# A change to a kernel

A Trainium2 kernel in raw Bass. Each change is traced through the code before it is run; then its result is given, and at the end why.

## The inputs

From the reference program:

~~~python
D_MODEL = 1024
BATCH = 1
SEQ = 1024
DEPTH = 2
GRID_W = 64
CTX_LEN = 256
N_EVEN = (DEPTH + 1) // 2
N_ODD = DEPTH // 2
MOD_CHUNKS = 6
EPS = 1e-6
CHUNK = 128
GMLP_GROUP_W = 128
D_GMLP = D_MODEL // 2
GMLP_GROUPS = D_GMLP // GMLP_GROUP_W
FOURIER_GROUP_W = 128
D_FOURIER = D_MODEL // 2
FOURIER_GROUPS = D_FOURIER // FOURIER_GROUP_W
EVEN_IN = 2 * D_GMLP + D_FOURIER
EVEN_MIX = D_GMLP + D_FOURIER
HEAD_DIM = 64
N_HEADS = (D_MODEL // 2) // HEAD_DIM
N_KV_HEADS = 2
Q_PER_KV = N_HEADS // N_KV_HEADS
WINDOW = 128
ATT_BLOCK = 128
AXIS_DIM = HEAD_DIM // 2
ROPE_BASE = 10000.0
D_CONV = D_MODEL // 2
CONV_WIDTH = 3
Q_W = N_HEADS * HEAD_DIM
KV_W = N_KV_HEADS * HEAD_DIM
ODD_SPLITS = (Q_W, Q_W + KV_W, Q_W + 2 * KV_W, Q_W + 2 * KV_W + D_CONV, Q_W + 2 * KV_W + 2 * D_CONV)
ODD_IN = Q_W + 2 * KV_W + 3 * D_CONV
ODD_MIX = Q_W + D_CONV
N_EXPERTS = 64
TOP_K = 6
D_EXPERT = 256
D_SHARED = 256
ROUTED_SCALE = 2.5
EXPERT_BLOCK = 128
_drawn_inputs = setup_inputs
def setup_inputs(seed: int = 0) -> dict:
    key = jax.random.key(seed)
    k = jax.random.split(key, 26)
    d = D_MODEL
    def nrm(kk, shape, scale):
        return jax.random.normal(kk, shape, jnp.float32) * scale
    return {
        "x": nrm(k[0], (BATCH, SEQ, d), 1.0),
        "c": nrm(k[1], (BATCH, d), 1.0),
        "ctx": nrm(k[2], (BATCH, CTX_LEN, d), 1.0),
        "c_ctx": nrm(k[3], (d,), 1.0),
        "ada_w": nrm(k[4], (DEPTH, d, MOD_CHUNKS * d), 0.01),
        "ada_b": nrm(k[5], (DEPTH, MOD_CHUNKS * d), 0.02),
        "norm1_g": 1.0 + nrm(k[6], (DEPTH, d), 0.02),
        "norm2_g": 1.0 + nrm(k[7], (DEPTH, d), 0.02),
        "ev_w_in": nrm(k[8], (N_EVEN, d, EVEN_IN), d ** -0.5),
        "ev_w_s": nrm(k[9], (N_EVEN, GMLP_GROUPS, CHUNK, CHUNK), CHUNK ** -0.5),
        "ev_b_s": 1.0 + nrm(k[10], (N_EVEN, GMLP_GROUPS, CHUNK), 0.02),
        "ev_w_out": nrm(k[11], (N_EVEN, EVEN_MIX, d), EVEN_MIX ** -0.5),
        "od_w_in": nrm(k[12], (N_ODD, d, ODD_IN), d ** -0.5),
        "od_q_norm_g": 1.0 + nrm(k[13], (N_ODD, HEAD_DIM), 0.02),
        "od_k_norm_g": 1.0 + nrm(k[14], (N_ODD, HEAD_DIM), 0.02),
        "od_sink": nrm(k[15], (N_ODD, N_HEADS), 0.5),
        "od_conv_w": nrm(k[16], (N_ODD, CONV_WIDTH, D_CONV), CONV_WIDTH ** -0.5),
        "od_w_out": nrm(k[17], (N_ODD, ODD_MIX, d), ODD_MIX ** -0.5),
        "router_w": nrm(k[18], (DEPTH, d, N_EXPERTS), d ** -0.5),
        "router_b": nrm(k[19], (DEPTH, N_EXPERTS), 0.01),
        "exp_w_gate": nrm(k[20], (DEPTH, N_EXPERTS, d, D_EXPERT), d ** -0.5),
        "exp_w_up": nrm(k[21], (DEPTH, N_EXPERTS, d, D_EXPERT), d ** -0.5),
        "exp_w_down": nrm(k[22], (DEPTH, N_EXPERTS, D_EXPERT, d), D_EXPERT ** -0.5),
        "sh_w_gate": nrm(k[23], (DEPTH, d, D_SHARED), d ** -0.5),
        "sh_w_up": nrm(k[24], (DEPTH, d, D_SHARED), d ** -0.5),
        "sh_w_down": nrm(k[25], (DEPTH, D_SHARED, d), D_SHARED ** -0.5),
    }
def setup_inputs(seed=0):
    import zlib
    import numpy as np
    out = dict(_drawn_inputs(seed))
    spreads = {}
    factors = {'ctx': 4.28,
     'c_ctx': 2.861,
     'norm1_g': 3.633,
     'ev_b_s': 5.468,
     'od_q_norm_g': 49.982,
     'od_k_norm_g': 48.606,
     'od_sink': 8.0,
     'norm2_g': 3.302}
    for name, (base, spread) in spreads.items():
        noise = np.random.default_rng([zlib.crc32(name.encode()), seed]).standard_normal(out[name].shape)
        drawn = base * np.exp(spread * noise) if base else spread * noise
        out[name] = __import__('jax').numpy.asarray(drawn.astype(out[name].dtype))
    for name, factor in factors.items():
        out[name] = (out[name] * factor).astype(out[name].dtype)
    return out
~~~

## The kernel

This version passes the check below. Parts that the changes do not touch are left out, as marked.

~~~python
from contextlib import ExitStack
import numpy as np
import concourse.bass as bass
from concourse import mybir
F32, BF16, I32, U32 = mybir.dt.float32, mybir.dt.bfloat16, mybir.dt.int32, mybir.dt.uint32
ALU = mybir.AluOpType
ACT = mybir.ActivationFunctionType
AX = mybir.AxisListType
ds = bass.ds
P = 128
D = 1024
KT = D // P
SEQ, CTX = 1024, 256
LT, CT = SEQ // P, CTX // P
NT = LT + CT
TOK = SEQ + CTX
EPS = 1e-6
HALF = D // 2
EVEN_IN = 3 * HALF
HEADS, KVH, DH = 8, 2, 64
QW, KVW = HEADS * DH, KVH * DH
ODD_IN = QW + 2 * KVW + 3 * HALF
ROPE = DH // 4
NE, TOPK, DE = 64, 6, 256
SCALE_ROUTED = 2.5
MOD = 6 * D
BANK = 512
KEYS = 3 * P + CTX
MASKED = -1e30
def blocks_bound(tokens):
    n = (tokens * TOPK + NE * (UNIT - 1) + P - 1) // P
    return n + n % 2
UNIT = P // 2
HALF_Y = TOK
NBLK = blocks_bound(TOK)
TABLE = NBLK + 4
DUMMY = 4 * TOK
SLOT = 2 * KT * DE + 2 * D
RING = 5
W_COLS = 20480
SHARED_AT = KT * D + KT * NE + 5 * D
class Machine:
    def __init__(self, nc, ctx, io):
        self.nc, self.ctx, self.io, self.sems = nc, ctx, io, {}
        def sb(name, shape, dt=F32):
            return ctx.enter_context(nc.sbuf_tensor(name, shape, dt))
        self.ht = sb("ht", [P, KT * TOK])
        self.arena = sb("arena", [P, W_COLS + KT * TOK])
        self.w = self.arena[:, 0:W_COLS]
        self.mx = self.arena[:, W_COLS:W_COLS + KT * TOK]
        self.bc = sb("bc", [P, 4 * D])
        self.gt = sb("gt", [P, 2 * D])
        self.st = sb("st", [P, 2 * D])
        self.kv = sb("kv", [P, NT * 2 * KVW])
        self.ident = sb("ident", [P, P])
        self.ones = sb("ones", [P, P], BF16)
        self.before = sb("before", [P, P], BF16)
        self.iota_e = sb("iota_e", [P, NE])
        self.iota_unit = sb("iota_unit", [P, 2])
        self.iota_rank = sb("iota_rank", [P, 2])
        self.band = sb("band", [P, 3 * P])
        self.cond = sb("cond", [P, KT, 32])
        self.ss = sb("ss", [P, NT])
        self.rstd = sb("rstd", [P, NT])
# ... lines 65 to 72 stand in the diff
            return nc.dram_tensor(name, shape, dt).ap()
        self.modrow = dram("modrow", [2, 2, MOD])
        self.xres = dram("xres", [TOK, D])
        self.h2 = dram("h2", [TOK, D])
        self.y = [dram(f"y{i}", [2 * HALF_Y, D]) for i in range(2)]
        self.slot_table = dram("slot_table", [TABLE * P, 2], I32)
        self.block_expert = dram("block_expert", [4, P], I32)
        self.stage_done = self.sem("stage_done")
    def sem(self, name):
        if name not in self.sems:
            self.sems[name] = self.ctx.enter_context(self.nc.semaphore(name))
        return self.sems[name]
    def bank(self, n, cols=BANK):
        return self.ps[:, n * BANK:n * BANK + cols]
    def meet(self, eng, n):
        eng.drain().then_inc(self.stage_done, 1)
        eng.wait_ge(self.stage_done, 5 * n)
def wait_some(eng, sem, value):
    if not (isinstance(value, int) and value == 0):
        eng.wait_ge(sem, value)
def settle(eng, sem):
    eng.sem_inc(sem)
def bcast(row, parts=P):
    return row.partition_broadcast(parts)
def along(ap, axis, shape):
    return ap.unsqueeze(axis).broadcast_to(shape)
class Stage:
    def __init__(self, m):
        self.m, self.nc = m, m.nc
        self.mine = []
    def signals(self, stage, names):
        return [self.own(f"{stage}_{name}") for name in names.split()]
    def own(self, name):
        self.mine.append(self.m.sem(name))
        return self.mine[-1]
    def sync(self, sp):
        pass
    def pool(self, pool):
        pass
    def act(self, act):
        pass
    def dve(self, dve):
        pass
    def pe(self, pe):
        pass
class Setup(Stage):
    def __init__(self, m):
        super().__init__(m)
        self.made, self.loaded = self.signals("setup", "made loaded")
    def sync(self, sp):
        m, io = self.m, self.m.io
        sp.dma_start(m.st[:, 0:KT], io["c"].rearrange("o (p k) -> (o p) k", k=KT)).then_inc(self.loaded, 16)
        sp.dma_start(m.st[:, KT:2 * KT], io["c_ctx"].rearrange("(p k) -> p k", k=KT)).then_inc(self.loaded, 16)
    def act(self, act):
        m = self.m
        act.wait_ge(self.loaded, 32)
        act.wait_ge(self.made, 1)
        self.nc.scalar.activation(m.cond[:, :, 0:2].rearrange("p k c -> p c k"),
                                  m.st[:, 0:2 * KT].rearrange("p (c k) -> p c k", c=2), ACT.Silu)
    def pool(self, pool):
        m, nc = self.m, self.nc
        g = nc.gpsimd
# ... lines 135 to 140 left out
        g.iota(m.iota_unit[:, :], [[UNIT, 2]], base=0, channel_multiplier=P, allow_small_or_imprecise_dtypes=True)
# ... lines 142 to 151 left out
class Modulation(Stage):
# ... lines 153 to 156 left out
    def __init__(self, m, layer):
        super().__init__(m)
        self.product, self.rows, self.ready, self.stored = self.signals("mod", "product rows ready stored")
        self.layer = layer
# ... lines 161 to 164 left out
    def sync(self, sp):
        m, io, L = self.m, self.m.io, self.layer
        w = io["ada_w"][L].rearrange("(p k) n -> p k n", k=KT)
        for k in range(KT):
# ... lines 169 to 171 left out
            if k == 0:
                for g in range(self.GROUPS):
                    part = slice(32 * g, 32 * g + 32)
# ... lines 175 to 193 left out
    def dve(self, dve):
# ... lines 195 to 200 left out
        for g in range(self.GROUPS):
            c = slice(2 * BANK, 3 * BANK) if g % 2 == 0 else slice(0, BANK)
# ... lines 203 to 206 left out
class NormIn(Stage):
    def __init__(self, m, layer):
        super().__init__(m)
        self.mods, self.x_new, self.squared, self.varied, self.rooted = self.signals("norm", "mods x_new squared varied rooted")
        self.hready, self.transposed, self.hta, self.htd = self.signals("norm", "hready transposed hta htd")
        self.rows, self.rows_out = self.signals("in", "rows rows_out")
        self.layer = layer
# ... lines 214 to 216 left out
        if layer == 0:
# ... lines 218 to 222 left out
    def parts(self, t):
        return self.cols if self.layer == 0 or t < LT else self.cols[1:]
    def row_out(self, t, i):
        m = self.m
        if self.layer == 0:
# ... lines 228 to 230 left out
        return m.kv[:, t * 2 * KVW:(t + 1) * 2 * KVW]
# ... lines 232 to 234 left out
    def sync(self, sp):
        m, io, L = self.m, self.m.io, self.layer
# ... lines 237 to 244 left out
        for t in self.tiles:
# ... lines 246 to 249 left out
            tok = slice(t * P, (t + 1) * P)
            if L:
                src = m.xres[tok, :]
                sp.dma_start(self.yin(t), m.y[0][tok, :]).then_inc(self.xl[t % 2], 16)
                sp.dma_start(self.yin2(t), m.y[0][HALF_Y + t * P:HALF_Y + (t + 1) * P, :]).then_inc(self.xl[t % 2], 16)
            else:
                src = io["x"][0, tok, :] if t < LT else io["ctx"][0, t * P - SEQ:(t + 1) * P - SEQ, :]
            sp.dma_start(m.st[:, (t % 2) * D:(t % 2 + 1) * D], src).then_inc(self.xl[t % 2], 16)
# ... lines 258 to 265 left out
    def store_x(self, sp, t):
        m = self.m
        sp.wait_ge(self.x_new, t + 1)
        sp.dma_start(m.xres[t * P:(t + 1) * P, :],
                     m.st[:, (t % 2) * D:(t % 2 + 1) * D]).then_inc(self.xs[t % 2], 16)
# ... lines 271 to 276 left out
    def act(self, act):
        m, a = self.m, self.nc.scalar
        for t in range(NT + 2):
            if t < NT:
                x = m.st[:, (t % 2) * D:(t % 2 + 1) * D]
                if self.layer:
# ... lines 283 to 306 left out
    def dve(self, dve):
        m, v = self.m, self.nc.vector
        dve.wait_ge(self.mods, 16 * (6 if self.layer else 4))
        for t in range(NT + 1):
            if t < NT:
                x = m.st[:, (t % 2) * D:(t % 2 + 1) * D]
                c = 0 if t < LT else 1
                if self.layer:
# ... lines 315 to 362 left out
        last = te.transpose(m.ps[:, bank * BANK + k * P:bank * BANK + (k + 1) * P], by_slab[:, k, :], m.ident[:, :])
    return last
TOKEN_CHUNKS = [(0, 512), (512, 512), (1024, 256)]
class EvenProjections(Stage):
    def __init__(self, m):
        super().__init__(m)
        self.ws, self.wst, self.wst_sb, self.gelu_v, self.stats = self.signals("mix", "ws wst wst_sb gelu_v stats")
        self.std, self.vn, self.product, self.done, self.spatial = self.signals("mix", "std vn product done spatial")
        self.gated, self.bias, self.zero, self.zeroed = self.signals("mix", "gated bias zero zeroed")
    def sync(self, sp):
# ... lines 373 to 375 left out
        sp.dma_start(m.st[:, 0:512], bcast(io["ev_b_s"][0].rearrange("g p -> (g p)"))).then_inc(self.bias, 16)
        sp.wait_ge(self.zero, 1)
        for y in m.y:
            for r in range(HALF_Y, 2 * HALF_Y, P):
# ... lines 380 to 429 left out
    def dve(self, dve):
# ... lines 431 to 452 left out
        bias = m.st[:, 0:512].rearrange("p (g n) -> p g n", g=4)
        for t in range(NT):
            tmp = m.st[:, 512 + (t % 2) * 512:1024 + (t % 2) * 512].rearrange("p (g n) -> p g n", g=4)
# ... lines 456 to 460 left out
class Fourier(Stage):
    H = SEQ // 2
    def __init__(self, m):
        super().__init__(m)
        self.tables, self.channel, self.spread_a, self.spread_d, self.cosine = self.signals("mix", "tables channel spread_a spread_d cosine")
        self.sine, self.sin_sb, self.folded, self.ctx_sum, self.ctx_out = self.signals("mix", "sine sin_sb folded ctx_sum ctx_out")
# ... lines 467 to 515 left out
    def act(self, act):
# ... lines 517 to 520 left out
        for g in range(4):
# ... lines 522 to 524 left out
            a.copy(m.st[:, (g % 2) * 512:(g % 2 + 1) * 512], m.bank(3 * (g % 2) + 1)).then_inc(self.sin_sb, 1)
# ... lines 526 to 528 left out
    def dve(self, dve):
# ... lines 530 to 533 left out
        for g in range(4):
            out = m.mx[:, (4 + g) * TOK:(4 + g) * TOK + SEQ]
            cosines, sines = m.bank(3 * (g % 2)), m.st[:, (g % 2) * 512:(g % 2 + 1) * 512]
# ... lines 537 to 541 left out
class SideModulation:
# ... lines 543 to 547 left out
    def __init__(self, m, own, layer):
        self.m, self.nc, self.layer = m, m.nc, layer
# ... lines 550 to 555 left out
    def row(self):
        return self.m.kv[:, self.ROW_AT:self.ROW_AT + 3 * BANK]
    def gain(self):
        return self.m.w[:, self.GAIN_AT:self.GAIN_AT + BANK]
    def pool(self, pool):
        m, io, L, g = self.m, self.m.io, self.layer, self.nc.gpsimd
        bias = io["ada_b"][L].rearrange("(q g n) -> g q n", q=3, g=4)
        w = io["ada_w"][L].rearrange("(p k) n -> p k n", k=KT)
        for i in range(self.STEPS):
# ... lines 565 to 568 left out
            if i == 0:
                for s in range(4):
                    part = slice(32 * s, 32 * s + 32)
# ... lines 572 to 592 left out
    def take(self, dve, q):
# ... lines 594 to 601 left out
        half = slice(64, 128) if q == 0 else slice(0, 64)
        dve.wait_ge(self.evacuated, q + 1)
        last = v.scalar_tensor_tensor(part[half, :], part[half, :], 1.0, self.gain()[half, :], ALU.add, ALU.mult)
        if q == 2:
            last.then_inc(self.ready, 1)
class MixOut(Stage):
    def __init__(self, m, layer, tiles):
        super().__init__(m)
        self.mods, self.x_new, self.squared, self.varied, self.rooted = self.signals("norm", "mods x_new squared varied rooted")
        self.hready, self.transposed, self.hta, self.htd = self.signals("norm", "hready transposed hta htd")
        self.wl, self.product, self.gated_y, self.logit, self.logit_out = self.signals("out", "wl product gated_y logit logit_out")
        self.layer, self.tiles = layer, tiles
# ... lines 614 to 616 left out
        self.side = SideModulation(m, self.own, 1) if layer == 0 else None
# ... lines 618 to 632 left out
    def x(self, t):
        return self.m.st[:, (t % 2) * D:(t % 2 + 1) * D]
    def load_weights(self, sp):
        m, io, L = self.m, self.m.io, self.layer
# ... lines 637 to 647 left out
    def prefetch_shared(self, sp):
        m, io, L = self.m, self.m.io, self.layer
        for part in expert_parts(m, SHARED_AT, io["sh_w_gate"][L], io["sh_w_up"][L], io["sh_w_down"][L]):
            sp.dma_start(*part).then_inc(self.shared_w, 16)
    def sync(self, sp):
        m, io, L = self.m, self.m.io, self.layer
# ... lines 654 to 661 left out
        for t in range(n + 1):
            if t < n:
                tok = slice(t * P, (t + 1) * P)
# ... lines 665 to 672 left out
            if t >= 1:
                u = t - 1
                tok = slice(u * P, (u + 1) * P)
# ... lines 676 to 742 left out
    def pe(self, pe):
        m, te = self.m, self.nc.tensor
        n = self.tiles
        pe.wait_ge(self.wl, 64 if self.layer else 32)
# ... lines 747 to 777 left out
class OddProjections(Stage):
# ... lines 779 to 784 left out
    def __init__(self, m):
        super().__init__(m)
        self.tables, self.means, self.std, self.product, self.gin_out = self.signals("mix", "tables means std product gin_out")
        self.z_out, self.out_done = self.signals("mix", "z_out out_done")
# ... lines 789 to 819 left out
    def act(self, act):
# ... lines 821 to 824 left out
        for i in range(4):
            for half in range(2):
# ... lines 827 to 830 left out
                a.copy(m.st[:, half * BANK:(half + 1) * BANK], m.bank(n % 8)).then_inc(self.gin_out, 1)
    def dve(self, dve):
        m, v = self.m, self.nc.vector
        zc, yc, gin = m.gt[:, 0:SEQ + 2], m.st[:, D:2 * D], m.st[:, 0:D]
        v.memset(m.gt[:, 0:SEQ + 2], 0.0)
        q = m.mx[:, 0:LT * QW].rearrange("p (h d) -> p h d", d=DH)
        k = m.kv[:, :].rearrange("p (t c) -> p t c", t=NT)[:, :, 0:KVW].rearrange("p t (h d) -> p t h d", d=DH)
# ... lines 838 to 864 left out
    def turn(self, dve, t):
# ... lines 866 to 868 left out
        for src, dst, heads, tmp in (
                (m.mx[:, t * QW:(t + 1) * QW], m.bc[:, t * QW:(t + 1) * QW], HEADS, m.w[:, self.QTMP_AT:20480]),
                (m.kv[:, t * 2 * KVW:t * 2 * KVW + KVW], m.kv[:, t * 2 * KVW:t * 2 * KVW + KVW], KVH,
# ... lines 872 to 886 left out
        for i, (src, dst, c, s, a, b, c1, d) in enumerate(jobs):
# ... lines 888 to 893 left out
            for g in range(KVH):
                h = slice(g * n, (g + 1) * n)
                v.tensor_tensor(pairs[:, g, :, :, 0, :], a[:, h], b[:, h], ALU.subtract)
                v.tensor_tensor(pairs[:, g, :, :, 1, :], c1[:, h], d[:, h], ALU.add)
    def conv(self, dve, i, zc, yc, gin):
# ... lines 899 to 914 left out
        for half in range(2):
            n = 6 * i + 4 + half
            dve.wait_ge(self.product, n + 1)
            c = slice(half * BANK, (half + 1) * BANK)
            v.tensor_tensor(m.mx[:, (4 + i) * TOK + half * BANK:(4 + i) * TOK + (half + 1) * BANK], yc[:, c],
                            m.bank(n % 8), ALU.mult).then_inc(self.out_done, 1)
class Attention(Stage):
# ... lines 922 to 931 left out
    def __init__(self, m):
        super().__init__(m)
        self.sink, self.sink_neg, self.kt_made, self.keys_sb, self.q_t = self.signals("mix", "sink sink_neg kt_made keys_sb q_t")
        self.q_sb, self.scored, self.band_out, self.ctx_out, self.maxed = self.signals("mix", "q_sb scored band_out ctx_out maxed")
        self.exped, self.den, self.diag_made, self.turned, self.pt_a = self.signals("mix", "exped den diag_made turned pt_a")
        self.pt_d, self.product, self.r_made, self.r_sb, self.o_out = self.signals("mix", "pt_d product r_made r_sb o_out")
# ... lines 938 to 989 left out
    def pe(self, pe):
# ... lines 991 to 996 left out
        def score(i):
            t, j = divmod(i, 4)
            n, first = self.band_width(t), self.key_tiles(t)[0]
            lhs = [self.qt(t)[h * DH:(h + 1) * DH, j, :] for h in range(KVH)]
            for h in range(KVH):
                te.matmul(m.bank(h, n), lhs[h], self.kt(h, first, n), start=True, stop=True)
# ... lines 1003 to 1016 left out
        def p_v(t):
# ... lines 1018 to 1024 left out
            for c, u in enumerate(keys):
                for h in range(KVH):
                    last = te.matmul(m.bank(6)[h * DH:(h + 1) * DH, :], m.kv[:, u * 2 * KVW + KVW + h * DH:u * 2 * KVW + KVW + (h + 1) * DH],
# ... lines 1028 to 1036 left out
        for t in range(NT):
            last = te.transpose(m.ps[:, t * P:(t + 1) * P], m.kv[:, t * 2 * KVW:t * 2 * KVW + KVW], m.ident[:, :])
# ... lines 1039 to 1073 left out
        bank = self.m.bank(4 + n % 2, len(part) * P).rearrange("p (c n) -> p c n", n=P)
# ... lines 1075 to 1117 left out
    def dve(self, dve):
# ... lines 1119 to 1131 left out
        for s in range(self.UNITS + 2):
            t, j = divmod(s, 4)
            if s < self.UNITS:
                n = self.band_width(t)
                at = P if t == 0 else 0
# ... lines 1137 to 1139 left out
                v.scalar_tensor_tensor(x[:, :, 0:n], m.ps[:, 0:2 * BANK].rearrange("p (h c) -> p h c", h=2)[:, :, 0:n],
                                       DH ** -0.5, along(mask[:, at:at + n], 1, [P, 2, n]), ALU.mult, ALU.add).then_inc(self.band_out, 1)
# ... lines 1142 to 1167 left out
class Route(Stage):
# ... lines 1169 to 1176 left out
    def __init__(self, m, layer, tiles, experts):
        super().__init__(m)
        self.shared_w, self.bias, self.gate_up, self.silu_done, self.h_made = self.signals("route", "shared_w bias gate_up silu_done h_made")
        self.h_t, self.ht_sb, self.down, self.y_sb, self.sig = self.signals("route", "h_t ht_sb down y_sb sig")
        self.mask, self.ranked, self.default_made, self.default_stored, self.placed = self.signals("route", "mask ranked default_made default_stored placed")
        self.table, self.expert_out, self.regs_in = self.signals("route", "table expert_out regs_in")
        self.ys = [self.own(f"route_y{i}") for i in range(2)]
        self.scattered = m.sem(f"route_scattered_{layer}")
        self.layer, self.n, self.experts = layer, tiles, experts
    def gt(self, at, n):
        return self.m.gt[:, at:at + n]
    def table_rows(self):
        return self.m.slot_table.rearrange("(p b) c -> p (b c)", b=TABLE)
    def sync(self, sp):
        m, io, L, n = self.m, self.m.io, self.layer, self.n
        sp.dma_start(self.gt(self.BIAS, NE), bcast(io["router_b"][L])).then_inc(self.bias, 16)
        sp.wait_ge(self.default_made, 1)
        sp.dma_start(self.table_rows(), m.slots[:, :, :].rearrange("p b c -> p (b c)")).then_inc(self.default_stored, 16)
        for s in self.experts.wl:
            sp.sem_inc(s)
        for t in range(n):
            sp.wait_ge(self.y_sb, t + 1)
            sp.dma_start(m.y[L][t * P:(t + 1) * P, :], m.bc[:, (t % 2) * D:(t % 2 + 1) * D]).then_inc(self.ys[t % 2], 16)
            if t == 3:
                sp.wait_ge(self.placed, 1)
                for c in range(4):
                    sp.dma_start(m.block_expert[c:c + 1, :].rearrange("o b -> b o"),
                                 self.gt(self.UNITS_I + c, 1).bitcast(I32)).then_inc(self.expert_out, 16)
# ... lines 1205 to 1210 left out
        sp.dma_start(m.slots[:, :, :].rearrange("p b c -> p (b c)"), self.table_rows()).then_inc(self.table, 16)
# ... lines 1212 to 1214 left out
    def multiply(self, engine, t):
        st = self.m.st
        return engine.tensor_tensor(st[:, D + 512:D + 768], st[:, D:D + 256], st[:, D + 256:D + 512], ALU.mult)
    def pool(self, pool):
        m, g, n = self.m, self.nc.gpsimd, self.n
        g.iota(m.slots[:, :, 0], [[0, TABLE]], base=DUMMY, channel_multiplier=1)
        g.memset(m.slots[:, :, 1], 0)
        ent = self.gt(self.ENT, n * TOPK * 2).bitcast(I32).rearrange("p (i c) -> p i c", c=2)
# ... lines 1223 to 1232 left out
        for i in range(n * TOPK):
            g.indirect_dma_start(out=m.slot_table, out_offset=bass.IndirectOffsetOnAxis(
                ap=self.gt(self.DK + i, 1).bitcast(I32), axis=0), in_=ent[:, i, :], in_offset=None).then_inc(self.scattered, 16)
    def h_tile(self, t):
        return lambda k: self.m.ht[:, k * TOK + t * P:k * TOK + (t + 1) * P]
    def pe(self, pe):
        m, te, n = self.m, self.nc.tensor, self.n
        w = m.arena[:, SHARED_AT:SHARED_AT + SLOT]
        def turn_h(t):
            pe.wait_ge(self.h_made, t + 1)
            for k in range(2):
                last = te.transpose(m.bank(2)[:, k * P:(k + 1) * P], h_slab(m.st[:, D + 512:D + 768], k), m.ident[:, :])
            last.then_inc(self.h_t, 1)
        def down(t):
# ... lines 1247 to 1249 left out
            down_product(te, m, m.st[:, D + 768:D + 1024], w[:, 2 * KT * DE:], 3).then_inc(self.down, 1)
        pe.wait_ge(self.shared_w, 48)
        for t in range(n):
# ... lines 1253 to 1256 left out
            gate_up_product(te, m.bank(t % 2), self.h_tile(t), w[:, 0:2 * KT * DE]).then_inc(self.gate_up, 1)
            if t:
                down(t - 1)
# ... lines 1260 to 1262 left out
        down(n - 1)
# ... lines 1264 to 1273 left out
    def act(self, act):
# ... lines 1275 to 1277 left out
        def h_out(t):
            act.wait_ge(self.h_t, t + 1)
            if t:
                act.wait_ge(self.down, t)
            a.copy(m.st[:, D + 768:D + 1024], m.bank(2, 256)).then_inc(self.ht_sb, 1)
        def y_out(t):
            act.wait_ge(self.down, t + 1)
            if t >= 2:
                act.wait_ge(self.ys[t % 2], 16 * (t // 2))
            a.copy(m.bc[:, (t % 2) * D:(t % 2 + 1) * D], m.ps[:, 3 * BANK:5 * BANK]).then_inc(self.y_sb, 1)
        for t in range(n):
            if t:
                h_out(t - 1)
            act.wait_ge(self.gate_up, t + 1)
            if t:
                act.wait_ge(self.h_made, t)
            a.activation(m.st[:, D:D + 256], m.bank(t % 2)[:, 0:256], ACT.Silu).then_inc(self.silu_done, 1)
            a.copy(m.st[:, D + 256:D + 512], m.bank(t % 2)[:, 256:512]).then_inc(self.silu_done, 1)
            if t:
                y_out(t - 1)
        h_out(n - 1)
        y_out(n - 1)
    def dve(self, dve):
        m, v, n = self.m, self.nc.vector, self.n
        N = n * TOPK
        mx = lambda at, k: m.mx[:, at:at + k]
# ... lines 1304 to 1334 left out
        def picked(table, at):
# ... lines 1336 to 1338 left out
            v.tensor_reduce(self.gt(at, N), product, AX.X, ALU.add)
# ... lines 1340 to 1354 left out
        cnt = self.gt(self.CNT, NE).bitcast(I32)
        pad, pend, pstart = self.gt(self.PAD, NE), self.gt(self.PEND, NE), self.gt(self.PSTART, NE)
        filled, incl = self.gt(self.FILLED, NE), self.gt(self.INCL, NE)
        v.tensor_scalar(cnt, counts, float(UNIT - 1), None, ALU.add)
        dve.drain()
        v.tensor_scalar(cnt, cnt, 6, 6, ALU.logical_shift_right, ALU.logical_shift_left)
# ... lines 1361 to 1374 left out
        picked(mx(self.SEL, n * NE), self.GK)
        dest, row, blk = self.gt(self.DK, N).bitcast(I32), self.gt(self.DROW, N), self.gt(self.DBLK, N).bitcast(I32)
        v.tensor_copy(dest, self.gt(self.GK, N))
        dve.drain()
        v.tensor_scalar(blk, dest, 7, None, ALU.logical_shift_right)
        dve.drain()
        v.tensor_copy(row, blk)
        dve.drain()
        v.tensor_scalar(row, row, float(1 - P * TABLE), None, ALU.mult)
        dve.drain()
        v.scalar_tensor_tensor(dest, self.gt(self.GK, N), float(TABLE), row, ALU.mult, ALU.add).then_inc(self.placed, 1)
        for t in range(self.ON_POOL, n):
            dve.wait_ge(self.silu_done, 2 * t + 2)
            dve.wait_ge(self.h_t, t)
            self.multiply(v, t).then_inc(self.h_made, 1)
    def pass_tables(self, dve, pad, pend, filled, incl):
        m, v = self.m, self.nc.vector
        below = [self.gt(self.LE + i * NE, NE) for i in range(4)]
        units, as_int = self.gt(self.UNITS, 4), self.gt(self.UNITS_I, 4).bitcast(I32)
        last, ends = self.gt(self.LASTRANK, 1), self.gt(self.LASTRANK + 1, 2).bitcast(I32)
        for i in range(2):
            v.tensor_scalar(below[i], pend, m.iota_unit[:, i:i + 1], None, ALU.is_le)
            v.tensor_scalar(below[2 + i], incl, m.iota_rank[:, i:i + 1], None, ALU.is_le)
            v.tensor_scalar(ends[:, i:i + 1], pend[:, NE - 1:NE], float(UNIT - i * P), None, ALU.add)
        v.tensor_scalar(last, incl[:, NE - 1:NE], -1.0, None, ALU.add)
        dve.drain()
        for i in range(2):
            v.tensor_tensor(below[i], below[i], filled, ALU.mult)
        v.tensor_tensor(below[3], below[3], pad, ALU.mult)
        v.tensor_scalar(m.regs[0:1, 4 * P:4 * P + 2], ends[0:1, :], 7, None, ALU.logical_shift_right)
        dve.drain()
        v.tensor_reduce(units, self.gt(self.LE, 4 * NE).rearrange("p (i e) -> p i e", e=NE), AX.X, ALU.add)
        dve.drain()
        v.tensor_scalar(units[:, 0:2], units[:, 0:2], last, None, ALU.min)
        v.tensor_scalar(units[:, 2:3], units[:, 2:3], float(NE - 1), None, ALU.min)
        v.tensor_scalar(units[:, 3:4], units[:, 3:4], float(UNIT), None, ALU.add)
        dve.drain()
        v.tensor_copy(as_int, units)
        dve.drain()
        v.tensor_scalar(as_int[:, 3:4], as_int[:, 3:4], 7, None, ALU.logical_shift_right)
        dve.drain()
def expert_parts(m, at, gate, up, down):
    n = KT * DE
    cut = lambda o, k: m.arena[:, ds(at + o, n)].rearrange("p (k n) -> p k n", k=k)
    return [(cut(0, KT), gate.rearrange("(p k) n -> p k n", k=KT)),
            (cut(n, KT), up.rearrange("(p k) n -> p k n", k=KT)),
            (cut(2 * n, 2), down.rearrange("(p k) n -> p k n", k=2))]
def gate_up_product(te, bank, tile, w):
    both = w.rearrange("p (h k n) -> p k h n", h=2, k=KT)
    for k in range(KT):
        last = te.matmul(bank.rearrange("p (h n) -> p h n", h=2), tile(k), both[:, k], start=(k == 0), stop=(k == KT - 1))
    return last
def h_slab(h, k):
    return h.rearrange("p (c k) -> p k c", k=2)[:, k, :]
def down_product(te, m, h_t, w, bank):
    down = w.rearrange("p (k n) -> p k n", k=2)
    for half in range(2):
        for k in range(2):
            last = te.matmul(m.bank(bank + half), h_t[:, k * P:(k + 1) * P], down[:, k, half * BANK:(half + 1) * BANK],
                             start=(k == 0), stop=(k == 1))
    return last
# ... lines 1436 to 1444 stand in the diff
        self.xl = [m.sem(f"moe_rows{i}_{layer}") for i in range(2)]
        self.added = m.sem(f"moe_added_{layer}")
    def load(self, sp, e, slot):
        io, L = self.m.io, self.layer
        for dst, src in expert_parts(self.m, slot * SLOT, *(
                io[f"exp_w_{s}"][L, ds(e, 1)].rearrange("o r n -> (o r) n") for s in ("gate", "up", "down"))):
            sp.dma_start(dst, src).then_inc(self.wl[slot], 16)
    def used(self, eng):
        return eng.value_load(self.m.regs[0:1, 4 * P:4 * P + 1], min_val=1, max_val=self.nblk)
    def expert(self, eng, rank):
        return eng.value_load(self.m.regs[0:1, ds(2 * P + rank, 1)], min_val=0, max_val=NE - 1)
    def rank(self, eng, unit, b):
        return eng.value_load(self.m.regs[0:1, ds(unit * P + b, 1)], min_val=0, max_val=NE - 1)
    def loaded(self, eng, rank):
        for slot in range(RING):
            eng.wait_ge(self.wl[slot], ((rank + (RING - slot)) // RING) * 48 + 1)
    def held(self, parity):
# ... lines 1462 to 1467 stand in the diff
        with eng.Fori(0, self.nblk // 2) as i:
            b = 2 * i + 1
            with eng.If(b < used):
                body(b, 1, False)
                with eng.If(b + 1 < used):
                    body(b + 1, 0, False)
        return eng.value_load(self.m.regs[0:1, 4 * P + 1:4 * P + 2], min_val=0, max_val=self.nblk - 1)
    def sync(self, sp):
        m = self.m
        def refill(rank, slot):
            passes = sp.value_load(m.regs[0:1, ds(3 * P + rank - RING, 1)], min_val=1, max_val=self.nblk)
            expert = self.expert(sp, rank)
            sp.wait_ge(self.down, passes + 1)
            self.load(sp, expert, slot)
        sp.wait_ge(self.xl[0], 64)
        for r in range(2, RING):
            self.load(sp, self.expert(sp, r), r)
        with sp.Fori(1, NE // RING) as i:
            for slot in range(RING):
                refill(RING * i + slot, slot)
        for r in range(NE // RING * RING, NE):
            refill(r, r % RING)
        for slot in range(RING):
            sp.wait_ge(self.wl[slot], 48 * ((NE - slot + RING - 1) // RING) + 1)
    def rows(self, parity):
        return self.m.bc[:, parity * D:(parity + 1) * D]
    def rows_t(self, parity):
        return self.m.bc[:, (2 + parity) * D:(3 + parity) * D]
# ... lines 1496 to 1535 stand in the diff
        settle(pool, self.pool_settled)
    def pe(self, pe):
        m, te = self.m, self.nc.tensor
        def two_units(out, lhs, first, second, start, stop):
            te.matmul(out[0:UNIT], lhs[:, 0:UNIT], first, start=start, stop=stop)
            return te.matmul(out[UNIT:P], lhs[:, UNIT:P], second, start=start, stop=stop)
        def turn_h(b):
            pe.wait_ge(self.h_made, b + 1)
            for k in range(2):
                last = two_units(m.bank(3)[:, k * P:(k + 1) * P], h_slab(m.st[:, D + 256:D + 512], k), m.ident[:, :],
                                 m.ident[:, :], True, True)
            last.then_inc(self.h_t, 1)
        def down(b, rank):
            w = (rank % RING) * SLOT
            pe.wait_ge(self.ht_sb, b + 1)
            pe.wait_ge(self.held_d, b + 1)
            wait_some(pe, self.y_a, b)
            wait_some(pe, self.y_d, b)
            ring = m.arena[:, ds(w + 2 * KT * DE, 2 * D)].rearrange("p (k n) -> p k n", k=2)
            held = self.held_down().rearrange("p (k n) -> p k n", k=2)
            for half in range(2):
                for k in range(2):
                    c = slice(half * BANK, (half + 1) * BANK)
                    last = two_units(m.bank(4 + half), m.st[:, D + 512 + k * P:D + 512 + (k + 1) * P],
                                     ring[:, k, c], held[:, k, c], k == 0, k == 1)
            last.then_inc(self.down, 1)
        pe.sem_inc(self.down)
        def body(b, parity, first):
            if not first:
                turn_h(b - 1)
            rank = self.rank(pe, 0, b)
            self.loaded(pe, rank)
            pe.wait_ge(self.held_gu, b + 1)
            pe.wait_ge(self.x_t, b + 1)
            w = (rank % RING) * SLOT
            ring = m.arena[:, ds(w, 2 * KT * DE)].rearrange("p (h k n) -> p k h n", h=2, k=KT)
            held = self.held(parity).rearrange("p (h k n) -> p k h n", h=2, k=KT)
            out = m.bank(0).rearrange("p (h n) -> p h n", h=2)
            for k in range(KT):
                last = two_units(out, self.rows_t(parity)[:, k * P:(k + 1) * P], ring[:, k], held[:, k], k == 0, k == KT - 1)
            last.then_inc(self.gate_up, 1)
            if not first:
                down(b - 1, self.rank(pe, 0, b - 1))
        final = self.blocks(pe, body)
        turn_h(final)
        down(final, self.rank(pe, 0, final))
    def gate(self, b):
        return self.m.slots[:, ds(b, 1), 1:2].rearrange("p b c -> p (b c)").bitcast(F32)
    def act(self, act):
        m, a = self.m, self.nc.scalar
        def h_out(b):
# ... lines 1587 to 1649 stand in the diff
        super().__init__(m)
        self.scaled_d, self.scaled_p, self.ready_d, self.ready_p = self.signals("final", "scaled_d scaled_p ready_d ready_p")
        self.out_done = self.own("final_out")
        self.yl = [self.own(f"final_y{t}") for t in range(LT)]
        self.gl = self.own("final_gate")
    def x(self, t):
        return self.m.ht[:, t * D:(t + 1) * D]
    def y(self, t):
        return self.m.arena[:, t * D:(t + 1) * D]
    def y2(self, t):
        return self.m.arena[:, (LT + t) * D:(LT + t + 1) * D]
    def gate(self):
        return self.m.ht[:, LT * D:(LT + 1) * D]
    def sync(self, sp):
        m, out = self.m, self.m.io["out"]
        sp.dma_start(self.gate(), bcast(m.modrow[1, 0, 5 * D:6 * D])).then_inc(self.gl, 16)
        for t in range(LT):
            sp.dma_start(self.x(t), m.xres[t * P:(t + 1) * P, :]).then_inc(self.yl[t], 16)
            sp.dma_start(self.y(t), m.y[1][t * P:(t + 1) * P, :]).then_inc(self.yl[t], 16)
            sp.dma_start(self.y2(t), m.y[1][HALF_Y + t * P:HALF_Y + (t + 1) * P, :]).then_inc(self.yl[t], 16)
        done_d = done_p = 0
        for t in range(LT):
            if t in self.ON_POOL:
                done_p += 1
                sp.wait_ge(self.ready_p, done_p)
            else:
                done_d += 1
                sp.wait_ge(self.ready_d, done_d)
            sp.dma_start(out[0, t * P:(t + 1) * P, :], self.x(t)).then_inc(self.out_done, 16)
        sp.wait_ge(self.out_done, 16 * LT)
    def pool(self, pool):
        m, g = self.m, self.nc.gpsimd
        pool.wait_ge(self.gl, 16)
        for i, t in enumerate(self.ON_POOL):
            pool.wait_ge(self.yl[t], 48)
            g.tensor_tensor(self.y(t), self.y(t), self.y2(t), ALU.add).then_inc(self.scaled_p, 1)
            pool.wait_ge(self.scaled_p, 2 * i + 1)
            g.tensor_tensor(self.y(t), self.y(t), self.gate(), ALU.mult).then_inc(self.scaled_p, 1)
            pool.wait_ge(self.scaled_p, 2 * i + 2)
            g.tensor_tensor(self.x(t), self.x(t), self.y(t), ALU.add).then_inc(self.ready_p, 1)
    def dve(self, dve):
        m, v = self.m, self.nc.vector
        dve.wait_ge(self.gl, 16)
        for i, t in enumerate(x for x in range(LT) if x not in self.ON_POOL):
            dve.wait_ge(self.yl[t], 48)
            v.tensor_tensor(self.y(t), self.y(t), self.y2(t), ALU.add).then_inc(self.scaled_d, 1)
            dve.wait_ge(self.scaled_d, 2 * i + 1)
            v.tensor_tensor(self.y(t), self.y(t), self.gate(), ALU.mult).then_inc(self.scaled_d, 1)
            dve.wait_ge(self.scaled_d, 2 * i + 2)
            v.tensor_tensor(self.x(t), self.x(t), self.y(t), ALU.add).then_inc(self.ready_d, 1)
def build(nc, io, upto=99):
    with ExitStack() as ctx:
        m = Machine(nc, ctx, io)
        output = Output(m)
        experts = [Experts(m, 0, NT), Experts(m, 1, LT)]
        stages = [Setup(m), Modulation(m, 0), NormIn(m, 0), EvenProjections(m), Fourier(m), MixOut(m, 0, NT),
                  Route(m, 0, NT, experts[0]), experts[0],
                  NormIn(m, 1), OddProjections(m), Attention(m), MixOut(m, 1, LT),
                  Route(m, 1, LT, experts[1]), experts[1], output][:upto]
        block = ctx.enter_context(nc.Block())
        @block.sync
# ... lines 1711 to 1741 left out
def shape_tables():
# ... lines 1743 to 1748 left out
    scale = 1 / np.sqrt(SEQ * n)
    c, s = dft(np.arange(SEQ), np.arange(SEQ // 2), SEQ)
    seq = (np.stack([c, s], 1) * scale).reshape(LT, P, 2 * SEQ // 2).transpose(1, 0, 2).reshape(P, -1)
    mid = (np.cos(np.pi * np.arange(SEQ)) * scale).reshape(LT, P).T
# ... lines 1753 to 1776 left out
~~~

## The check

Each version is built for the chip and then run in the instruction-level simulator with its race detector on. The run must end, and the outputs must be finite and agree with the reference within bounds. A version can fail by a data race, a semaphore race, a deadlock, NaN or inf, wrong values, a read of memory that it has not written, or a refusal by the build. The simulator fills memory that was never written with NaN and refuses most reads of bytes that still belong to an earlier tile. The race detector takes semaphore waits and drains, with what follows from them, as order. Queue order serves between TensorE's matmuls and transposes, except in the row-tile case below; on another engine it does not order a compute instruction's write after an earlier compute instruction's read, whatever the distance. It also counts as data races, when nothing orders them, two engines on one PSUM bank and 32-partition quadrant, reads included; two matmuls from different row tiles of one tiling mode into one bank and quadrant; and two Pool instructions in which different Q7 cores both read or both write the same 16 partitions, the cores being counted from each operand's start partition. A wait on an engine's compute instruction covers its earlier compute instructions. Most reads of SBUF or PSUM bytes last written under another tensor's name are refused, padding included.

## Change 1, to the kernel above

~~~diff
--- before.py
+++ after.py
@@ -65,8 +65,7 @@
         self.logits = self.kv[:, 0:NT * NE].rearrange("p (t e) -> p t e", e=NE)
         self.slots = sb("slots", [P, TABLE, 2], I32)
         self.index = self.kv[:, NT * NE:NT * NE + 12].bitcast(I32)
-        self.quarter = self.kv[:, 1552:1552 + 4 * TABLE].bitcast(I32).rearrange("p (b c) -> p b c", c=4)
-        self.scatter_at = self.kv[:, 1552 + 4 * TABLE:1552 + 5 * TABLE].bitcast(I32)
+        self.rows_of = self.kv[:, 1552:1552 + 5 * TABLE].bitcast(I32).rearrange("p (b c) -> p b c", c=5)
         self.regs = self.kv[0:1, 1024:1024 + 4 * P + 2].bitcast(I32)
         self.ps = ctx.enter_context(nc.psum_tensor("ps", [P, 8 * BANK], F32))
         def dram(name, shape, dt=F32):
@@ -1436,9 +1435,9 @@
 class Experts(Stage):
     def __init__(self, m, layer, tiles):
         super().__init__(m)
-        self.index, self.quarters, self.x_t, self.gate_up = self.signals("moe", "index quarters x_t gate_up")
+        self.index, self.x_t, self.gate_up = self.signals("moe", "index x_t gate_up")
         self.silu_done, self.h_made, self.h_t, self.ht_sb, self.down = self.signals("moe", "silu_done h_made h_t ht_sb down")
-        self.y_a, self.y_d, self.pool_settled = self.signals("moe", "y_a y_d pool_settled")
+        self.y_a, self.y_d, self.y_free, self.pool_settled = self.signals("moe", "y_a y_d y_free pool_settled")
         self.held_gu, self.held_d = self.signals("moe", "held_gu held_d")
         self.layer, self.nblk = layer, blocks_bound(tiles * P)
         self.wl = [self.own(f"moe_w{i}") for i in range(RING)]
@@ -1462,6 +1461,8 @@
         return self.m.ht[:, parity * 2 * KT * DE:(parity + 1) * 2 * KT * DE]
     def held_down(self):
         return self.m.ht[:, 4 * KT * DE:4 * KT * DE + 2 * D]
+    def y_tile(self, i):
+        return self.m.st[:, 0:D] if i == 0 else self.m.gt[:, (i - 1) * D:i * D]
     def blocks(self, eng, body):
         used = self.used(eng)
         body(0, 0, True)
@@ -1496,40 +1497,36 @@
     def pool(self, pool):
         m, g = self.m, self.nc.gpsimd
         h2 = m.h2.rearrange("t (a n) -> (t a) n", a=4)
-        def fetch(b, parity, taken):
-            at = 4 * parity
-            g.tensor_copy(m.index[:, at:at + 4], m.quarter[:, ds(b, 1), :].rearrange("p b c -> p (b c)")).then_inc(self.index, 1)
-            pool.wait_ge(self.index, taken)
+        def fetch(b, parity):
+            pool.wait_ge(self.index, b + 1)
+            if not isinstance(b, int) or b >= 2:
+                pool.wait_ge(self.x_t, b - 1)
             settle(pool, self.pool_settled)
             for c in range(4):
+                at = 5 * parity + c
                 g.indirect_dma_start(out=self.rows(parity)[:, c * 256:(c + 1) * 256], out_offset=None, in_=h2,
-                                     in_offset=bass.IndirectOffsetOnAxis(ap=m.index[:, at + c:at + c + 1], axis=0),
+                                     in_offset=bass.IndirectOffsetOnAxis(ap=m.index[:, at:at + 1], axis=0),
                                      bounds_check=4 * TOK - 1, oob_is_err=False).then_inc(self.xl[parity], 16)
-        def scatter(b, i, taken):
-            g.tensor_copy(m.index[:, i:i + 1],
-                          m.scatter_at[:, ds(b, 1)]).then_inc(self.index, 1)
-            pool.wait_ge(self.index, taken)
+        def scatter(b, tile, at):
+            pool.wait_ge(self.y_d, b + 1)
             pool.wait_ge(self.y_a, b + 1)
-            pool.wait_ge(self.y_d, b + 1)
             wait_some(pool, self.added, 16 * b)
+            pool.sem_inc(self.y_free)
             settle(pool, self.pool_settled)
-            g.indirect_dma_start(out=m.y[self.layer], out_offset=bass.IndirectOffsetOnAxis(ap=m.index[:, i:i + 1], axis=0),
-                                 in_=m.st[:, 0:D], in_offset=None, compute_op=ALU.add,
+            g.indirect_dma_start(out=m.y[self.layer], out_offset=bass.IndirectOffsetOnAxis(ap=m.index[:, at:at + 1], axis=0),
+                                 in_=self.y_tile(tile), in_offset=None, compute_op=ALU.add,
                                  bounds_check=2 * HALF_Y - 1, oob_is_err=False).then_inc(self.added, 16)
-        pool.wait_ge(self.quarters, 1)
-        fetch(0, 0, 1)
-        fetch(1, 1, 2)
-        pool.wait_ge(self.x_t, 1)
-        fetch(2, 0, 3)
+        pool.sem_inc(self.y_free)
+        fetch(0, 0)
+        fetch(1, 1)
+        fetch(2, 0)
         def body(b, parity, first):
-            pool.wait_ge(self.x_t, b + 2)
-            fetch(b + 3, 1 - parity, 2 * b + 4 - (0 if first else 1))
-            if first:
-                pool.wait_ge(self.quarters, 2)
+            fetch(b + 3, 1 - parity)
             if not first:
-                scatter(b - 1, 9 - parity, 2 * b + 4)
+                scatter(b - 1, 1 - parity, 5 * (1 - parity) + 4)
         final = self.blocks(pool, body)
-        scatter(final, 10, 2 * final + 5)
+        pool.wait_ge(self.index, final + 5)
+        scatter(final, 2, 10)
         pool.wait_ge(self.added, 16 * final + 16)
         for parity in range(2):
             pool.wait_ge(self.xl[parity], ((final + (5 - parity)) // 2) * 64)
@@ -1587,63 +1584,77 @@
             act.wait_ge(self.h_t, b + 1)
             act.wait_ge(self.down, b + 1)
             a.copy(m.st[:, D + 512:D + 768], m.bank(3, 256)).then_inc(self.ht_sb, 1)
-        def y_out(b):
-            act.wait_ge(self.down, b + 2)
-            wait_some(act, self.added, 16 * b)
-            a.activation(m.st[:, 0:512], m.bank(4), ACT.Copy, scale=self.gate(b)).then_inc(self.y_a, 1)
         def hold_down(b):
             rank = self.rank(act, 1, b)
             self.loaded(act, rank)
             act.wait_ge(self.down, b + 1)
             a.copy(self.held_down(), m.arena[:, ds((rank % RING) * SLOT + 2 * KT * DE, 2 * D)]).then_inc(self.held_d, 1)
+        def y_out(b, tile, last=False):
+            act.wait_ge(self.down, b + 2)
+            if not last:
+                act.wait_ge(self.y_free, b + 1)
+            a.activation(self.y_tile(tile)[:, 0:BANK], m.bank(4), ACT.Copy, scale=self.gate(b)).then_inc(self.y_a, 1)
         def body(b, parity, first):
             if not first:
                 h_out(b - 1)
+                hold_down(b - 1)
             act.wait_ge(self.gate_up, b + 1)
             wait_some(act, self.h_made, b)
             a.activation(m.st[:, D:D + 256], m.bank(0)[:, 0:256], ACT.Silu).then_inc(self.silu_done, 1)
             if not first:
-                y_out(b - 1)
-            hold_down(b)
+                y_out(b - 1, 1 - parity)
         final = self.blocks(act, body)
         h_out(final)
-        y_out(final)
+        hold_down(final)
+        y_out(final, 2, True)
     def dve(self, dve):
         m, v = self.m, self.nc.vector
         def turn_rows(b, parity):
             dve.wait_ge(self.xl[parity], 32 * (b - parity) + 64)
             v.transpose(self.rows_t(parity).rearrange("p (k c j) -> p c k j", k=KT, c=4),
                         self.rows(parity).rearrange("p (c i k) -> p c k i", c=4, k=KT)).then_inc(self.x_t, 1)
-        def y_out(b):
-            dve.wait_ge(self.down, b + 2)
-            wait_some(dve, self.added, 16 * b)
-            v.tensor_scalar(m.st[:, 512:1024], m.bank(5), self.gate(b), None, ALU.mult).then_inc(self.y_d, 1)
-        def quarters(blocks):
+        def lists(blocks):
             for a in range(4):
                 for c in range(4):
-                    last = v.tensor_scalar(m.quarter[32 * a:32 * a + 32, blocks, c], m.slots[32 * c:32 * c + 32, blocks, 0],
-                                           2, a, ALU.logical_shift_left, ALU.bitwise_or)
-            last.then_inc(self.quarters, 1)
+                    v.tensor_scalar(m.rows_of[32 * a:32 * a + 32, blocks, c], m.slots[32 * c:32 * c + 32, blocks, 0],
+                                    2, a, ALU.logical_shift_left, ALU.bitwise_or)
+        def index(b, parity):
+            v.tensor_copy(m.index[:, 5 * parity:5 * parity + 5],
+                          m.rows_of[:, ds(b, 1), :].rearrange("p b c -> p (b c)")).then_inc(self.index, 1)
         def hold(b, parity):
             rank = self.rank(dve, 1, b)
             self.loaded(dve, rank)
             v.tensor_copy(self.held(parity), m.arena[:, ds((rank % RING) * SLOT, 2 * KT * DE)]).then_inc(self.held_gu, 1)
-        quarters(slice(0, 4))
+        def y_out(b, tile, last=False):
+            dve.wait_ge(self.down, b + 2)
+            if not last:
+                dve.wait_ge(self.y_free, b + 1)
+            v.tensor_scalar(self.y_tile(tile)[:, BANK:D], m.bank(5), self.gate(b), None, ALU.mult).then_inc(self.y_d, 1)
+        v.memset(m.rows_of[:, 0:4, 4:5], 0)
+        lists(slice(0, 4))
+        dve.drain()
+        index(0, 0)
+        index(1, 1)
         hold(0, 0)
-        v.tensor_copy(m.scatter_at[0:UNIT, :], m.slots[0:UNIT, :, 0])
-        v.tensor_scalar(m.scatter_at[UNIT:P, :], m.slots[UNIT:P, :, 0], HALF_Y, None, ALU.add)
-        quarters(slice(4, TABLE))
+        v.tensor_copy(m.rows_of[0:UNIT, 4:TABLE, 4], m.slots[0:UNIT, 0:TABLE - 4, 0])
+        v.tensor_scalar(m.rows_of[UNIT:P, 4:TABLE, 4], m.slots[UNIT:P, 0:TABLE - 4, 0], HALF_Y, None, ALU.add)
+        lists(slice(4, TABLE))
+        dve.drain()
         turn_rows(0, 0)
+        index(2, 0)
         def body(b, parity, first):
             wait_some(dve, self.gate_up, b)
             turn_rows(b + 1, 1 - parity)
+            index(b + 3, 1 - parity)
             hold(b + 1, 1 - parity)
             dve.wait_ge(self.silu_done, b + 1)
             wait_some(dve, self.h_t, b)
             v.tensor_tensor(m.st[:, D + 256:D + 512], m.st[:, D:D + 256], m.bank(0)[:, 256:512], ALU.mult).then_inc(self.h_made, 1)
             if not first:
-                y_out(b - 1)
-        y_out(self.blocks(dve, body))
+                y_out(b - 1, 1 - parity)
+        final = self.blocks(dve, body)
+        v.tensor_copy(m.index[:, 10:11], m.rows_of[:, ds(final + 4, 1), 4:5].rearrange("p b c -> p (b c)")).then_inc(self.index, 1)
+        y_out(final, 2, True)
 class Output(Stage):
     ON_POOL = (2, 5, 7)
     def __init__(self, m):
~~~

### Trace

1. The diff, hunk by hunk.
- Machine: `quarter` (4 columns per block) and `scatter_at` (1 per block) become `rows_of`, five columns per block in `kv` from column 1552.
- Signals: `quarters` goes and `y_free` comes.
- `y_tile(i)`: `st[:, 0:D]` for 0, `gt[:, 0:D]` for 1, `gt[:, D:2*D]` for 2.
- Pool: `g.tensor_copy` into `m.index` goes. `fetch` waits on `index` and `x_t`. `scatter` takes a tile and an index column and increments `y_free`.
- Act: `y_out` waits on `y_free`, and `hold_down(b)` becomes `hold_down(b - 1)` after `h_out(b - 1)`.
- DVE: `lists`, `index` (copies five columns into `m.index`), `y_out` with `y_free`, and a last copy into column 10.

2. Sizes. For 1280 tokens, (7680 + 4032 + 127)//128 = 92, so NBLK = 92 and TABLE = 96. `rows_of` spans 1552 to 1552 + 480 = 2032 of 2560 `kv` columns. `index` is `kv` 640:652, twelve columns, of which 0 to 10 are used. `regs` ends at 1538. Tile 2 ends at 2048, the width of `gt`. No overlap here, and no new SBUF.

3. Which block's scatter row lies in column 4? `m.rows_of[0:UNIT, 4:TABLE, 4]` takes `m.slots[0:UNIT, 0:TABLE - 4, 0]`, so entry n holds block n-4. `body(b)` runs `index(b + 3, 1 - parity)`, which delivers the rows of block b-1 in column 5*(1-parity)+4. `scatter(b - 1, 1 - parity, 5 * (1 - parity) + 4)` reads that column. The last copy reads entry final+4, at most 95. Entries 0 to 3 get 0 from the memset, so nothing is unwritten. The values match the old ones.

4. First reads of `rows_of`. `lists(slice(0, 4))` and the memset precede `dve.drain()`, then `index(0, 0)` and `index(1, 1)`. Entries 4 and up are written before the second `dve.drain()`, and `index(3, 1)` in `body(0)` follows it. `index(2, 0)` reads entry 2, made before the first drain. The read-after-write concern closes on the drains.

5. Counts of `index`. The preamble gives 3, `body(b)` brings b+4, and the bodies end at final+4, with the last copy at final+5. `pool.wait_ge(self.index, final + 5)` agrees. `fetch(n)` waits n+1, which is exactly its own copy. `scatter(b-1)` follows `fetch(b+3)`, whose wait is b+4, so its row list is present.

6. The fetch buffer. `fetch(b+3)` waits `x_t` >= b+2, the increment of `turn_rows(b+1)`, the last reader of that `rows` half. Closed.

7. Output tiles. `y_free` starts at 1, and `scatter(k)` brings it to k+2 after `added` >= 16k. `y_out(b)` waits b+1, the increment in `scatter(b-1)`, after scatters 0 to b-2 have landed. Tile b%2 was last read by `scatter(b-2)`, so its data are safe. The final block has tile 2 to itself, so it needs no wait. Each scatter waits for the earlier one, so `added` has one DMA in flight.

8. Could the moved `hold_down` deadlock? Act in `body(b)` waits `h_t` >= b and `down` >= b, then gives `held_d` = b. PE `down(b-1)` wants `held_d` >= b, and it comes after `gate_up(b)`, which needs nothing from that act step. `down` >= b is the initial one plus blocks 0 to b-2, which PE finishes in `body(b-1)`. No cycle. On Pool, `body(1)` needs `index` 5 and `x_t` 3, both made by DVE `body(1)` before its `y_out(0)`, which from Pool needs only `y_free` 1. No cycle there either.

9. Is `m.index` free when DVE rewrites it? Columns 0 to 3 first: `index(b+3)` overwrites the list of `fetch(b+1)`. DVE has just passed `dve.wait_ge(self.xl[parity], 32 * (b - parity) + 64)` for block b+1, the full count of its four DMAs. For `index(2, 0)` the wait in `turn_rows(0, 0)` covers `fetch(0)`. Closed for those four columns.

10. Column 4 has another reader. Take b = 3, parity 1. DVE runs `index(6, 0)` and writes `m.index[:, 0:5]`. `scatter(0, 0, 4)`, in Pool `body(1)`, uses `m.index[:, 4:5]` as its offsets. Does DVE know that scatter has read them?
- `xl[0]` for block 4: `fetch(4)` is issued in Pool `body(1)` before `scatter(0)`. Its completion says nothing of the scatter.
- `y_out(1)` at the end of DVE `body(2)` waits `y_free` >= 2. That value comes from `pool.sem_inc(self.y_free)` inside `scatter(0)`, and the `indirect_dma_start` stands after that increment. It shows at most that the scatter is about to be issued.
- `gate_up` >= 3 is PE block 2. Behind it lies `down(0)`, which waits for `y_a` and `y_d` of earlier blocks only.
- `down` >= 3 in `y_out(1)` is PE `down(1)`, needing `y_a` and `y_d` >= 1, which are writes to the tile, not the scatter's reads.
- `silu_done` in `body(2)` leads to act `body(2)`, before its own `y_out(1)`, and `h_t` leads to PE's `turn_h(1)`, which waits for `h_made` and not for the scatter.
- `added` is no longer waited on by DVE or act. Only `scatter(1)` on Pool waits for 16, and its `y_free` value 3 is first awaited by `y_out(2)`, at the end of DVE `body(3)`, after `index(6, 0)`.

11. General trip, b = 41: `index(44, 0)` against `scatter(38)`, which uses column 4. DVE has seen `y_free` >= 40, made by `scatter(38)` before its DMA and after scatters 0 to 37. The gap is the same one scatter on every trip. The other parity has it at column 9, from b = 4 with `scatter(1)`. The removed code copied the scatter list on Pool into column 8 or 9 after the previous scatter's `added` wait, which covered the scatter two blocks back. That order went with the copy.

12. Could timing or queue order close it? The writer is VectorE and the reader is a Pool-issued indirect DMA. The Trainium skill's DMA page ("DMA: Bandwidth & Descriptors") says that the ordering an author has for a DMA is its completion semaphore. Even if the offsets are read when the descriptors are generated, that follows the `y_free` increment, so neither reading of the instruction gives an edge. The transpose before `index(b + 3)` makes an actual wrong row unlikely, but the detector takes waits and drains, not elapsed time.

13. Remaining places. The column 10 copy has one writer and one reader. The clear of the signals lies in left-out lines. `y_free` is incremented by Pool's `sem_inc` alone, so no wait on it can be met by differing increments. The new operands (int32 SBUF copies, shifts, memset, indirect offsets of one column) have the forms already in use.

14. Weighing. Tile data, counts, row values and deadlock all close. One access is open on every schedule from block 3 of layer 0: DVE's `index(b + 3, 1 - parity)` writes the offset column that `scatter(b - 3)` may still be reading. A random routing of 7680 entries gives at least 60 blocks, so that trip is reached. The forecast is a data race on `m.index`, reported before any value comparison.

Verdict before the run: it fails with a data race (chance of passing: 7 in 100).

### Result

The version failed with a data race.

~~~text
RaceCondition: Single-core race (core 0)
WRITE(kv) without proper synchronization with prior op READ(kv) that updates moe_added_0 to 16, but this WRITE only waited on moe_added_0 >= 0.
Prior Instruction I-2032 :  PL DMACopy out=[dt.float32@y0_set:[[1024, 2560], [1, 1024]]] in=[dt.float32@st_set:[[2048, 128], [1, 1024]], dt.int32@kv_set+644:[[2560, 128], [1, 1]], R[Pool_val_2559_2030]] queue=qPoolDynamic mode=Copy oob_is_err=False cce_op=AluOpType.add single_packet=False ant_dge_precooked=False  update:S[moe_added_0]+=16
Current Instruction I-5218 : DVE TensorCopy out=[dt.int32@kv_set+640:[[2560, 128], [1, 5]]] in=[dt.int32@kv_set:R[DVE_tmp_5227][[2560, 128], [1, 5]]]  update:S[moe_index]++1
~~~

## Trying a fix

Step 10 found this. The DVE copy into `kv_set+640` is `index(6, 0)`; the `PL DMACopy` reading offsets at `kv_set+644` is `scatter(0)`, which takes `moe_added_0` to 16. A repair must order each `index(b + 3)` after `scatter(b - 3)` lands; `y_free` >= b does.

~~~diff
--- before.py
+++ after.py
@@ -1646,4 +1646,5 @@
             wait_some(dve, self.gate_up, b)
             turn_rows(b + 1, 1 - parity)
+            wait_some(dve, self.y_free, b)
             index(b + 3, 1 - parity)
             hold(b + 1, 1 - parity)
~~~

`y_free` reaches b in `scatter(b - 2)`, after Pool waited for `added` >= 16*(b - 2), so `scatter(b - 3)` has landed. Both parities are covered. No cycle appears: `scatter(b - 2)` needs only indices, row turns and `y_out(b - 2)` from DVE's previous body. The remaining risk is a fault that the early stop hid, such as in the tile reuse through `y_free` or the moved `hold_down`; both recount cleanly. Chance of passing: 82 in 100.

The patched version passed the check.

The run confirms that the check passes with the added wait. It did not run the patched version on a chip. The patch cures the fault. It orders a little more than the offset column needs: the whole five-column copy, and DVE's `hold(b + 1, 1 - parity)` behind it, now follow `scatter(b - 2)`'s increment of `y_free`, though the fetch columns did not need it. `fetch(b + 3)` already followed that increment, since Pool issues it after `scatter(b - 2)`. Moving `index(b + 3, 1 - parity)` behind `y_out(b - 1, 1 - parity)` would give the same order; no run tested that.

## Why change 1 failed

The deciding rule is in the Trainium skill's page "DMA: Bandwidth & Descriptors": what a DMA has done is known to others by its completion semaphore. An increment made before its issue vouches only for the DMAs that earlier waits or drains cover.

Before the change, Pool itself copied the scatter list into columns 8 and 9, behind the previous scatter's `added` wait, so the last reader of that column had landed.

A chip lacks the order too and could scatter to wrong rows; how often is not known.

The trace in hindsight. The forecast was right, and step 10 decided it: it named the writer, the reader and the increment placed before the DMA. Step 12's remark that the transpose makes a wrong row "unlikely" is an estimate of timing that no run shows. The pass of the patched version bears out, in the simulator, the closings of steps 5 to 9 on counts, tiles and deadlock. Step 13 left the clearing of signals to lines not printed.

To carry over. When index lists for two DMAs are merged into one buffer written by another engine, check the release of each column against the completion of its own last reader. A semaphore incremented before a DMA is issued vouches only for the DMAs that waits or drains before that increment cover.
